# A change to a kernel

A Trainium2 kernel in Tile. Each change is traced through the code before it is run; then its result is given, and at the end why.

## The inputs

From the reference program:

~~~python
D_MODEL = 1024
BATCH = 1
SEQ = 256
DEPTH = 2
N_MIXERS = 2
N_HEADS = 16
HEAD_DIM = D_MODEL // N_HEADS
MOBA_BLOCK = 256
MOBA_TOPK = 3
Q_CHUNK = 32
ROPE_THETA = 10000.0
CONV_WIDTH = 3
D_FF = 2816
RMS_EPS = 1e-6
NEG_INF = -1e30
N_CONV_LAYERS = (DEPTH + 1) // 2
N_ATTN_LAYERS = DEPTH // 2
DEPTH_2 = 1
HEAD_DIM_2 = 64
Q_BLOCK = 128
EPS = 1e-6
NEG = -1e30
FORCE_SCORE = 1e4
SB_HEADS = 8
SB_W = SB_HEADS * HEAD_DIM_2
NSA_HEADS = 8
NSA_GROUPS = 2
NSA_HPG = NSA_HEADS // NSA_GROUPS
NSA_W = NSA_HEADS * HEAD_DIM_2
NSA_KV_W = NSA_GROUPS * HEAD_DIM_2
CMP_LEN = 32
CMP_STRIDE = 16
SEL_BLOCK = 64
SEL_TOPN = 4
WINDOW = 256
HGRN_HEADS = 4
HGRN_DK = 128
HGRN_DV = 128
HGRN_K_W = HGRN_HEADS * HGRN_DK
HGRN_V_W = HGRN_HEADS * HGRN_DV
HGRN_CHUNK = 64
N_BRANCH = 3
IN_SPLITS = (SB_W, SB_W, SB_W, NSA_W, 6 * NSA_KV_W, 3 * NSA_HEADS, HGRN_K_W, HGRN_K_W, HGRN_V_W, HGRN_V_W, N_BRANCH * D_MODEL)
IN_WIDTH = sum(IN_SPLITS)
PEER_HEADS = 8
PEER_NKEYS = 128
PEER_TOPK = 16
def setup_inputs(seed=0):
    out = dict(first_inputs(seed))
    for name, value in second_inputs(seed + 1).items():
        if name != "x":
            out[name + "_2"] = value
    return out
def setup_inputs(seed=0):
    import zlib
    import numpy as np
    out = dict(_drawn_inputs(seed))
    spreads = {}
    factors = {'ffn_norm': 3.174,
     'norm_mix_2': 6.92,
     'norm_ffn_2': 64.0,
     'nsa_cmp_pe_2': 31.928,
     'hgrn_norm_2': 24.224,
     'norm_final_2': 8.1}
    for name, (base, spread) in spreads.items():
        noise = np.random.default_rng([zlib.crc32(name.encode()), seed]).standard_normal(out[name].shape)
        drawn = base * np.exp(spread * noise) if base else spread * noise
        out[name] = jnp.asarray(drawn.astype(out[name].dtype))
    for name, factor in factors.items():
        out[name] = (out[name] * factor).astype(out[name].dtype)
    return out
~~~

## The kernel

This version passes the check below. Parts that the changes do not touch are left out, as marked.

~~~python
from collections import deque
from contextlib import ExitStack
import numpy as np
import concourse.bass as bass
import concourse.tile as tile
from concourse import mybir
from concourse._compat import with_exitstack
F32 = mybir.dt.float32
F32R = mybir.dt.float32r
BF16 = mybir.dt.bfloat16
I32 = mybir.dt.int32
U32 = mybir.dt.uint32
# ... lines 13 to 16 left out
P = 128
T = 256
D = 1024
NK = D // P
# ... lines 21 to 28 left out
def _weights(inp):
# ... lines 30 to 32 left out
    def cols(w, name, order, per=8):
        kpb = 8 // per
# ... lines 35 to 52 left out
    qk = [np.concatenate([64 * (4 * a + h) + 32 * x + half for h in range(4)]) for a in range(4) for x in range(2)]
# ... lines 54 to 63 left out
    hq, hf, hi, hg = (c[2840 + 512 * i:2840 + 512 * (i + 1)] for i in range(4))
# ... lines 65 to 106 left out
def _constants():
# ... lines 108 to 115 left out
    put("ident", np.eye(P))
# ... lines 117 to 124 left out
    put("sb_one", -np.ones((P, P)))
# ... lines 126 to 173 left out
class Stream:
    def __init__(self, nc, w, names, raw, hl, ahead=2):
        self.nc, self.w, self.names, self.raw, self.hl = nc, w, names, raw, hl
# ... lines 177 to 181 left out
            t = self.raw.tile([P, D], F32, name="raw")
# ... lines 183 to 185 left out
    def _split(self, upto):
        nc = self.nc
        while self.n_split < min(upto, len(self.names)):
            b = self.n_split
            self._load(b + RAW)
            raw = self.r.pop(b)
            hi = self.hl.tile([P, D], F32R, name="hi")
            lo = self.hl.tile([P, D], F32R, name="lo")
            nc.scalar.activation(hi, raw, AF.Copy)
# ... lines 195 to 197 left out
    def get(self, name):
# ... lines 199 to 202 left out
        return self.s.pop(b)
class K:
# ... lines 205 to 229 left out
    def bank(self):
        return self.ps.tile([P, 512], F32, name="bank", tag="bank", bufs=8)
    def later(self, fn, cost, key=None):
        self.queue.append((fn, cost, key))
    def pop(self):
        fn, cost, key = self.queue.popleft()
        fn()
        self.done.add(key)
        return cost
    def need(self, key):
        while key not in self.done:
            self.credit -= self.pop()
    def pump(self, credit):
        self.credit = min(self.credit + credit, 2 * credit)
        while self.credit > 0:
            if self.queue:
                self.credit -= self.pop()
            elif self.fill:
                try:
                    self.credit -= next(self.fill[0])
                except StopIteration:
                    self.fill.pop(0)
# ... lines 252 to 256 left out
    def mm3(self, out, wh, wl, xh, xl, start, stop):
        mm = self.nc.tensor.matmul
        mm(out, wh, xh, start=start, stop=False, skip_group_check=True)
        mm(out, wh, xl, start=False, stop=False, skip_group_check=True)
        mm(out, wl, xh, start=False, stop=stop, skip_group_check=True)
    def lin(self, name, nm, nk, xh, xl, kpb=1, hooks=None, need=None, credit=1.45):
        acc = [self.bank() for _ in range((nm + 1) // 2)]
        outs = [acc[m // 2][:, (m % 2) * T:(m % 2 + 1) * T] for m in range(nm)]
        for kb in range(nk // kpb):
            hi, lo = self.W.get(name)
            for j in range(kpb):
                k = kb * kpb + j
                if need:
                    self.need(need(k))
                for m in range(nm):
                    c = slice((j * nm + m) * P, (j * nm + m + 1) * P)
                    self.mm3(outs[m], hi[:, c], lo[:, c], xh(k), xl(k), k == 0 and m % 2 == 0, k == nk - 1)
            if hooks and kb in hooks:
                hooks[kb]()
            self.pump(credit)
        return acc
    def lin_tok(self, name, xh, xl, w=512, nch=2, hooks=None, credit=1.45):
        acc = [[self.bank() for _ in range(nch)] for _ in range(2)]
        for k in range(NK):
            hi, lo = self.W.get(name)
            for tt in range(2):
                ts = slice(tt * P, (tt + 1) * P)
                for ch in range(nch):
                    c = slice(ch * 512, ch * 512 + w)
                    o = acc[tt][ch][:, :w]
                    mm = self.nc.tensor.matmul
                    mm(o, xh(k)[:, ts], hi[:, c], start=k == 0, stop=False, skip_group_check=True)
                    mm(o, xl(k)[:, ts], hi[:, c], start=False, stop=False, skip_group_check=True)
                    mm(o, xh(k)[:, ts], lo[:, c], start=False, stop=k == NK - 1, skip_group_check=True)
            if hooks and k in hooks:
                hooks[k]()
            self.pump(credit)
        return acc
    def split(self, hi, lo, src):
        self.nc.scalar.activation(hi, src, AF.Copy)
        self.nc.vector.tensor_tensor(lo, src, hi.bitcast(F32), ALU.subtract)
    def residual(self, acc, g, hl=True, xh=None, xl=None):
        nc = self.nc
        xh, xl = (self.xh, self.xl) if xh is None else (xh, xl)
        sq = self.sq = self.sqp.tile([P, NK, T], F32, name="sq")
        self.serial += 1
        serial = self.serial
        def one(m):
# ... lines 305 to 307 left out
            if hl:
                nc.scalar.activation(xh[:, m], x, AF.Copy, scale=g[:, m:m + 1])
                nc.vector.scalar_tensor_tensor(xl[:, m], x, g[:, m:m + 1], xh[:, m].bitcast(F32), ALU.mult, ALU.subtract)
            nc.scalar.activation(sq[:, m], x, AF.Square)
        for m in range(NK):
            self.later(lambda m=m: one(m), 0.75, ("x", m, serial))
        return lambda k: ("x", k, serial)
    def rstd(self, sq=None, pool=None, width=D, cols=T, tag="rstd"):
        nc = self.nc
        mm = nc.tensor.matmul
        n = cols // P
        if sq is None:
            self.need(("x", NK - 1, self.serial))
            s = self.small.tile([P, cols], F32, name="ssum")
            nc.vector.tensor_reduce(s, self.sq.rearrange("p m t -> p t m"), AX.X, ALU.add)
            sq = [s]
        b = self.bank()
        for t in range(n):
            for m, s in enumerate(sq):
                mm(b[:, t:t + 1], s[:, t * P:(t + 1) * P], self.ones[:, 0:1], start=t == 0 and m == 0, stop=m == len(sq) - 1, skip_group_check=True)
        v = self.small.tile([P, 8], F32, name="rs_v")[:, :n]
        w = self.small.tile([P, 8], F32, name="rs_w")[:, :n]
        r = (pool or self.small).tile([P, 8], F32, name=tag + "_t")[:, :n]
        nc.scalar.activation(w, b[:, :n], AF.Sqrt, bias=self.eps, scale=1.0 / width)
        nc.vector.tensor_scalar(v, b[:, :n], 1.0 / width, EPS, ALU.mult, ALU.add)
        nc.vector.reciprocal(r, w)
        nc.vector.tensor_tensor(v, v, r, ALU.mult)
        nc.vector.tensor_tensor(v, v, r, ALU.mult)
# ... lines 336 to 350 stand in the diff
        raw = ctx.enter_context(tc.tile_pool(name="raw", bufs=RAW, reuse_waits="tile"))
        hl = ctx.enter_context(tc.tile_pool(name="hl", bufs=3, reuse_waits="tile"))
        self.ps = ctx.enter_context(tc.tile_pool(name="ps", bufs=1, space=PSUM))
        self.pp = pp
        self.x = pp.tile([P, NK, T], F32, name="x")
# ... lines 356 to 363 left out
        self.ident = self.con_load(pp, "ident")
        self.ones = pp.tile([P, P], F32, name="ones")
        nc.gpsimd.memset(self.ones, 1.0)
        self.eps = pp.tile([P, 1], F32, name="eps")
        nc.gpsimd.memset(self.eps, EPS)
        self.xh = pp.tile([P, NK, T], F32R, name="xh")
        self.xl = pp.tile([P, NK, T], F32R, name="xl")
        with ExitStack() as c1:
            self.small = c1.enter_context(tc.tile_pool(name="small", bufs=2, reuse_waits="tile"))
            self.sqp = c1.enter_context(tc.tile_pool(name="sqp", bufs=1, reuse_waits="tile"))
            need = self.residual(None, self.vec("mix0"))
            acc = self.short_conv(need)
            need = self.residual(acc, self.vec("ffn0"))
            acc = self.ffn("fw0", need)
            need = self.residual(acc, self.vec("mix1"))
            acc = self.moba(need)
            need = self.residual(acc, self.vec("ffn1"))
            acc = self.ffn("fw1", need)
            acc = self.hybrid(acc)
        self.peer(acc)
    def short_conv(self, need):
        nc, tc = self.nc, self.tc
        xh, xl = (lambda k: self.xh[:, k]), (lambda k: self.xl[:, k])
        with ExitStack() as c:
            p = c.enter_context(tc.tile_pool(name="sc", bufs=1, reuse_waits="tile"))
            p2 = c.enter_context(tc.tile_pool(name="sc2", bufs=2, reuse_waits="tile"))
            taps = self.taps(p, "scw")
            cv = p.tile([P, NK, T + 2], F32, name="cv")
            nc.vector.memset(cv[:, :, 0:2], 0.0)
            y = p.tile([P, NK, T], F32, name="y")
            yh = p.tile([P, NK, T], F32R, name="yh")
# ... lines 395 to 401 stand in the diff
                cs = p2.tile([P, T], F32, name="cs")
                nc.vector.tensor_tensor(cs, b[:, :T], st["r2"], ALU.mult)
                nc.vector.tensor_tensor(cv[:, j, 2:], b[:, T:], cs, ALU.mult)
                w = [taps[:, t * NK + j:t * NK + j + 1] for t in range(3)]
                nc.scalar.activation(y[:, j], cv[:, j, 2:T + 2], AF.Copy, scale=w[2])
                nc.vector.scalar_tensor_tensor(y[:, j], cv[:, j, 1:T + 1], w[1], y[:, j], ALU.mult, ALU.add)
                nc.vector.scalar_tensor_tensor(y[:, j], cv[:, j, 0:T], w[0], y[:, j], ALU.mult, ALU.add)
            def gate(j, b):
                t = p2.tile([P, T], F32, name="t")
                nc.vector.tensor_tensor(t, b, st["r"], ALU.mult)
# ... lines 412 to 418 stand in the diff
            for j in range(NK):
                self.later(lambda j=j, b=acc[j // 2][:, (j % 2) * T:(j % 2 + 1) * T]: gate(j, b), 1.1, ("y", j))
            return self.lin("sc_out", 8, NK, lambda k: yh[:, k], lambda k: yl[:, k], need=lambda k: ("y", k))
    def ffn(self, fw, need):
        nc, tc = self.nc, self.tc
        xh, xl = (lambda k: self.xh[:, k]), (lambda k: self.xl[:, k])
        with ExitStack() as c:
            p = c.enter_context(tc.tile_pool(name="ff", bufs=1, reuse_waits="tile"))
            p2 = c.enter_context(tc.tile_pool(name="ff2", bufs=3, reuse_waits="tile"))
            NE = 8
            taps = self.taps(p, fw)
            ee = [p.tile([P, 2, T + 2], F32, name=f"e{i}") for i in range(NE)]
            for e in ee:
                nc.gpsimd.memset(e[:, :, 0:2], 0.0)
            ah = p.tile([P, NFF, T], F32R, name="ah")
            al = p.tile([P, NFF, T], F32R, name="al")
# ... lines 435 to 441 stand in the diff
            def conv(j, a):
                e = ee[j % NE]
                if a == 0:
                    ys[j] = p2.tile([P, 2, T], F32, name="y")
                y = ys[j]
                w = [taps[:, o:o + 1] for o in ((t * 2 + a) * NFF + j for t in range(3))]
                nc.scalar.activation(y[:, a], e[:, a, 2:], AF.Copy, scale=w[2])
# ... lines 449 to 452 left out
            def act(j):
                y = ys.pop(j)
                s = p2.tile([P, T], F32, name="s")
                nc.vector.tensor_tensor(s, y[:, 0], y[:, 1], ALU.mult)
# ... lines 457 to 463 stand in the diff
                    j = 4 * g + q
                    for a in range(2):
                        self.later(lambda j=j, a=a: conv(j, a), 0.8)
                    self.later(lambda j=j: act(j), 0.67, (fw, j))
            return self.lin("down", 8, NFF, lambda k: ah[:, k], lambda k: al[:, k], need=lambda k: (fw, k))
    def moba(self, need):
        nc, tc = self.nc, self.tc
        xh, xl = (lambda k: self.xh[:, k]), (lambda k: self.xl[:, k])
        H = 16
        with ExitStack() as c:
            p = c.enter_context(tc.tile_pool(name="mo", bufs=1, reuse_waits="tile"))
            p2 = c.enter_context(tc.tile_pool(name="mo2", bufs=2, reuse_waits="tile"))
# ... lines 476 to 479 left out
            k = p.tile([P, 4, 2, T], F32, name="k")
            v = p.tile([P, 2, D], F32, name="v")
            pt = p.tile([P, H, 384], F32, name="pt")
            oh = p.tile([P, NK, T], F32R, name="oh")
# ... lines 484 to 490 stand in the diff
            def rope(dst, a, b, cs, sn):
                ps = b.rearrange("p (x t) -> p x t", x=2)
                t1 = p2.tile([P, 2, T], F32, name="t1")
                t2 = p2.tile([P, 2, T], F32, name="t2")
                nc.vector.tensor_tensor(t1, ps, st[cs][:, None, :].to_broadcast([P, 2, T]), ALU.mult)
                nc.vector.tensor_tensor(t2, ps, st[sn][:, None, :].to_broadcast([P, 2, T]), ALU.mult)
                nc.vector.tensor_tensor(dst[:, a, 0], t1[:, 0], t2[:, 1], ALU.subtract)
                nc.vector.tensor_tensor(dst[:, a, 1], t1[:, 1], t2[:, 0], ALU.add)
            def scores(h):
                b = self.bank()
# ... lines 501 to 503 left out
                for o, qs, ke in ((b[:, 0:128], slice(0, 128), 128), (b[:, 128:384], slice(128, 256), 256)):
                    for x in range(2):
                        nc.tensor.matmul(o, qa[:, x, qs], ka[:, x, 0:ke], start=first, stop=x == 1, skip_group_check=True,
                                         tile_position=(rs.start, 0))
                        first = False
                return self.softmax_neg(p2, b, causal[:, 128:], causal)
            def transposes(h, pr):
                b = self.bank()
                for i in range(3):
                    nc.tensor.transpose(b[:, i * P:(i + 1) * P], pr[:, i * P:(i + 1) * P], self.ident)
                nc.scalar.activation(pt[:, h], b[:, :384], AF.Copy)
            def heads():
                pr = {}
                for h in range(H + 2):
                    if h < H:
                        self.need(("rope", h // 8))
                        pr[h] = scores(h)
                    if h >= 2:
# ... lines 522 to 528 stand in the diff
                    else:
                        self.later(lambda a=2 * g + i - 2, b=acc[i]: rope(k, a, b, "ck", "sk"), 1.9)
                self.later(lambda: None, 0, ("rope", g))
                if g == 0:
                    self.fill.append(heads())
            acc = self.lin_tok("v", xh, xl)
            for tt in range(2):
                for ch in range(2):
                    nc.scalar.activation(v[:, tt, ch * 512:(ch + 1) * 512], acc[tt][ch], AF.Copy, scale=st["rt"][:, tt:tt + 1])
            self.drain()
            for t in range(NK):
                if t % 2 == 0:
                    b = self.bank()
                o = b[:, (t % 2) * T:(t % 2 + 1) * T]
                for a in range(2):
# ... lines 544 to 546 left out
                    nc.tensor.matmul(oo, v[:, 0, hs], pt[:, h, 0:256], start=t % 2 == 0, stop=False, skip_group_check=True,
                                     tile_position=(0, 64 * a))
                    nc.tensor.matmul(oo[:, 128:], v[:, 1, hs], pt[:, h, 256:384], start=False, stop=True, skip_group_check=True,
# ... lines 550 to 552 left out
            return self.lin("o", 8, NK, lambda k: oh[:, k], lambda k: ol[:, k])
    def softmax_neg(self, pool, b, m0, m1, gate=None):
        nc = self.nc
        t = pool.tile([P, 384], F32, name="sm_t")
        st = pool.tile([P, 4], F32, name="sm_s")
        for i, (cs, m) in enumerate(((slice(0, 128), m0), (slice(128, 384), m1))):
            nc.vector.tensor_tensor_reduce(t[:, cs], b[:, cs], m, 1.0, 3e38, ALU.add, ALU.min, st[:, i:i + 1])
            nc.scalar.activation(t[:, cs], t[:, cs], AF.Exp, bias=st[:, i:i + 1], scale=-1.0, accum_out=st[:, 2 + i:3 + i])
        r = pool.tile([P, 2], F32, name="sm_r")
        nc.vector.reciprocal(r, st[:, 2:4])
# ... lines 563 to 567 left out
    def hybrid(self, acc):
        nc, tc = self.nc, self.tc
        xh, xl = (lambda k: self.xh[:, k]), (lambda k: self.xl[:, k])
        with ExitStack() as c:
            p = c.enter_context(tc.tile_pool(name="hy", bufs=1, reuse_waits="tile"))
            g = p.tile([P, NK], F32, name="g12")
            nc.vector.tensor_tensor(g, self.vec("final1"), self.vec("mix2"), ALU.mult)
# ... lines 575 to 581 stand in the diff
                        x = self.x[:, m]
                        nc.vector.scalar_tensor_tensor(x, x, self.vec("final1", m), st["r1"], ALU.mult, ALU.mult)
# ... lines 584 to 591 stand in the diff
                nc.vector.tensor_scalar(st["r8"], st["r"], 0.125, None, ALU.mult)
                st["rm8"] = p.tile([P, T], F32, name="r12m8")
                nc.vector.tensor_scalar(st["rm8"], st["r"], -0.125, None, ALU.mult)
                st["rt"] = p.tile([P, 2], F32, name="rt12")
                nc.vector.tensor_tensor(st["rt"], rt, st["r1t"], ALU.mult)
            def evac(dst, acc, r):
                self.later(lambda: nc.vector.tensor_tensor(dst, acc.rearrange("p (a t) -> p a t", a=2),
                                                           st[r][:, None, :].to_broadcast([P, 2, T]), ALU.mult), 0.6)
            def evac_tok(dst, acc, w=512):
                for tt in range(2):
                    self.later(lambda tt=tt: nc.scalar.activation(dst[:, tt], acc[tt][:, :w], AF.Copy, scale=st["rt"][:, tt:tt + 1]), 0.5)
            def fill(gen):
# ... lines 604 to 610 stand in the diff
                evac((sb_q, sb_k)[i // 2][:, 2 * (i % 2):2 * (i % 2) + 2], acc[i], "r8" if i < 2 else "r")
            acc = self.lin("hfq", 8, NK, xh, xl)
            hf = p.tile([P, 4, T], F32, name="hf")
            hq = p.tile([P, 4, T], F32, name="hq")
            hk = p.tile([P, 4, T], F32, name="hk")
            for i in range(4):
                evac((hf, hq)[i // 2][:, 2 * (i % 2):2 * (i % 2) + 2], acc[i], "r")
            self.later(lambda: self.hgrn_gates(p, hf, hq, hk), 3.0)
            acc = self.lin_tok("sbv_hi", xh, xl)
            sb_v = ps.tile([P, 2, 512], F32, name="sb_v")
# ... lines 621 to 624 left out
            fill(self.stick_breaking(sb_q, sb_k, sb_v, ob["sb"], psb))
            acc = self.lin("nsa", 8, NK, xh, xl)
# ... lines 627 to 629 left out
            evac(ns_q[:, 0:2], acc[0], "rm8")
            evac(ns_q[:, 2:4], acc[1], "rm8")
            evac(ns_k, acc[2], "r")
            evac(ns_c, acc[3], "r")
            hgg = p.tile([P, 4, T], F32, name="hgg")
            ns_v = p.tile([P, 2, 280], F32, name="ns_v")
            ga = [self.bank() for _ in range(2)]
            ta = [self.bank() for _ in range(2)]
            for k in range(NK):
                hi, lo = self.W.get("mix")
                for m in range(4):
                    cs = slice(m * P, (m + 1) * P)
                    self.mm3(ga[m // 2][:, (m % 2) * T:(m % 2 + 1) * T], hi[:, cs], lo[:, cs], xh(k), xl(k), k == 0 and m % 2 == 0, k == NK - 1)
                for tt in range(2):
                    ts = slice(tt * P, (tt + 1) * P)
                    o, cs = ta[tt][:, :280], slice(512, 792)
                    nc.tensor.matmul(o, xh(k)[:, ts], hi[:, cs], start=k == 0, stop=False, skip_group_check=True)
                    nc.tensor.matmul(o, xl(k)[:, ts], hi[:, cs], start=False, stop=False, skip_group_check=True)
                    nc.tensor.matmul(o, xh(k)[:, ts], lo[:, cs], start=False, stop=k == NK - 1, skip_group_check=True)
                self.pump(1.45)
            for i in range(2):
                evac(hgg[:, 2 * i:2 * i + 2], ga[i], "r")
            evac_tok(ns_v, ta, 280)
            gate = p.tile([P, 2, 24], F32, name="gate")
            def gates():
                nc.scalar.activation(gate, ns_v[:, :, 256:280], AF.Sigmoid)
                sg = self.sqp.tile([P, 4, T], F32, name="hsg", tag="sq")
# ... lines 657 to 660 left out
            self.later(gates, 1.5)
# ... lines 662 to 664 left out
            for b in range(3):
                acc = self.lin("merge", 8, NK, xh, xl, credit=2.3)
                for i in range(4):
                    evac(gm[:, 8 * b + 2 * i:8 * b + 2 * i + 2], acc[i], "r")
# ... lines 669 to 673 left out
            def merge(b, i, acc):
# ... lines 675 to 679 left out
                if b == 2:
                    self.split(self.xh[:, 2 * i:2 * i + 2], self.xl[:, 2 * i:2 * i + 2], s)
            order = ("sb", "nsa", "hg")
            def part(b, i):
                o = 4 * (b % 2) + 2 * i
                self.split(self.xh[:, o:o + 2], self.xl[:, o:o + 2], ob[order[b]][:, 2 * i:2 * i + 2])
            for i in range(2):
                self.later(lambda i=i: part(0, i), 0.6, ("part", 0, i))
            for b, n in enumerate(order):
                if b < 2:
                    for i in range(2):
                        self.later(lambda i=i, b=b + 1: part(b, i), 0.6, ("part", b + 1, i))
                o = 4 * (b % 2)
                acc = self.lin("w_" + n, 8, 4, lambda k: self.xh[:, o + k], lambda k: self.xl[:, o + k], need=lambda k: ("part", b, k // 2))
                for i in range(4):
                    self.later(lambda b=b, i=i, a=acc[i]: merge(b, i, a), 1.2 if b else 0.6, ("m", b, i))
            acc = self.lin("w_out", 8, NK, xh, xl, need=lambda k: ("m", 2, k // 2))
# ... lines 697 to 704 left out
                        yield next(g)
                    except StopIteration:
                        gens.remove(g)
    def stick_breaking(self, q, k, v, ov, done):
# ... lines 709 to 715 stand in the diff
            one = self.con_load(p, "sb_one")
            mm = nc.tensor.matmul
            def part1(h):
                rs = slice(64 * (h % 2), 64 * (h % 2) + 64)
                qa, ka = q[rs, h // 2], k[rs, h // 2]
                z = self.bank()
                mm(z[:, 0:256], ka[:, 0:128], qa, start=True, stop=False, skip_group_check=True, tile_position=(rs.start, 0))
                mm(z[:, 256:384], ka[:, 128:256], qa[:, 128:256], start=False, stop=False, skip_group_check=True, tile_position=(rs.start, 0))
                e = p2.tile([P, 384], F32, name="sb_e")
# ... lines 725 to 727 left out
                sp = p2.tile([P, 3, P], F32, name="sb_sp")
# ... lines 729 to 731 left out
            def part2(h, z, sp):
                mm(z[:, 0:256], tri, sp[:, 0:2], start=False, stop=False, skip_group_check=True)
                mm(z[:, 128:256], one, sp[:, 2], start=False, stop=True, skip_group_check=True)
                mm(z[:, 256:384], tri, sp[:, 2], start=False, stop=True, skip_group_check=True)
                a = p2.tile([P, 384], F32, name="sb_a")
                nc.vector.tensor_tensor(a, z[:, :384], madd, ALU.add)
                nc.scalar.activation(a, a, AF.Exp)
                return a
            def part3(h, a):
                if h % 4 == 0:
                    self.sb_o = self.bank()
                o = self.sb_o[64 * (h % 2):64 * (h % 2) + 64, (h // 2 % 2) * T:(h // 2 % 2 + 1) * T]
                hs = slice(64 * h, 64 * h + 64)
                mm(o, v[:, 0, hs], a[:, 0:256], start=h // 2 % 2 == 0, stop=False, skip_group_check=True, tile_position=(0, 64 * (h % 2)))
                mm(o[:, 128:], v[:, 1, hs], a[:, 256:384], start=False, stop=True, skip_group_check=True, tile_position=(0, 64 * (h % 2)))
# ... lines 747 to 760 stand in the diff
        nc, tc = self.nc, self.tc
        mm = nc.tensor.matmul
        if True:
            p = c.enter_context(tc.tile_pool(name="ns", bufs=1, reuse_waits="tile"))
            p2 = c.enter_context(tc.tile_pool(name="ns2", bufs=2, reuse_waits="tile"))
# ... lines 766 to 775 left out
            for i in range(2):
# ... lines 777 to 781 left out
                b = self.bank()
                for l in range(32):
                    for g in range(2):
                        gs = slice(64 * g, 64 * g + 64)
                        mm(b[gs, 0:15], wc[gs, l], xpe[gs, l], start=l == 0, stop=l == 31, skip_group_check=True, tile_position=(64 * g, 64 * g))
# ... lines 787 to 792 left out
            b = self.bank()
            nc.tensor.transpose(b[:, :P], vrep.rearrange("p a c -> p (a c)"), self.ident)
# ... lines 795 to 799 left out
            for g in range(2):
                gs = slice(64 * g, 64 * g + 64)
                b = self.bank()[:, :T]
                for tt in range(2):
                    for i in range(4):
                        o = tt * P + 32 * i
                        mm(b[:, o:o + 32], q[gs, i, tt * P:(tt + 1) * P], kc[gs], start=tt + i == 0, stop=True, skip_group_check=True,
# ... lines 807 to 820 left out
            b = self.bank()
            for g in range(2):
                for tt in range(2):
                    nc.tensor.transpose(b[:, (2 * g + tt) * P:(2 * g + tt + 1) * P], pc[:, tt, g * P:(g + 1) * P], self.ident)
# ... lines 825 to 827 left out
            def load_bias(h):
                t = p2.tile([P, 256], F32, name="alibi")
# ... lines 830 to 832 left out
            def scores(h, br, al):
# ... lines 834 to 836 left out
                b = self.bank()
                mm(b[:, 0:128], qa[:, 0:128], ka[:, 0:128], start=True, stop=True, skip_group_check=True, tile_position=(64 * g, 0))
                mm(b[:, 128:384], qa[:, 128:256], ka, start=False, stop=True, skip_group_check=True, tile_position=(64 * g, 0))
                return self.softmax_neg(p2, b, al[:, 128:], al, gate=gate[:, :, 3 * h + 1 + br])
            def transposes(pr):
                b = self.bank()
                for i in range(3):
                    nc.tensor.transpose(b[:, i * P:(i + 1) * P], pr[:, i * P:(i + 1) * P], self.ident)
                pt = p2.tile([P, 384], F32, name="ptn")
                nc.scalar.activation(pt, b[:, :384], AF.Copy)
                return pt
            def pv(h, br, pt):
                g, i = h // 4, h % 4
                gs = slice(64 * g, 64 * g + 64)
                if br == 0 and g == 0 and i % 2 == 0:
                    self.ns_o = self.bank()
                o = self.ns_o[gs, (i % 2) * T:(i % 2 + 1) * T]
                vs = slice(128 * br + 64 * g, 128 * br + 64 * g + 64)
                mm(o, v[:, 0, vs], pt[:, 0:256], start=br == 0 and i % 2 == 0, stop=False, skip_group_check=True, tile_position=(0, 64 * g))
                mm(o[:, 128:], v[:, 1, vs], pt[:, 256:384], start=False, stop=False, skip_group_check=True, tile_position=(0, 64 * g))
                if br == 1:
                    cs = slice(32 * i, 32 * i + 32)
                    mm(o, vc[cs, gs], pcT[cs, g], start=False, stop=True, skip_group_check=True, tile_position=(32 * i, 64 * g))
                    if g == 1 and i % 2 == 1:
                        nc.vector.tensor_copy(ov[:, i - 1:i + 1], self.ns_o.rearrange("p (a t) -> p a t", a=2))
            s1, s2, al = {}, {}, {}
            for n in range(len(units) + 2):
                if n < len(units):
# ... lines 865 to 867 left out
                    s1[n] = scores(h, br, al[h])
                if 0 <= n - 1 < len(units):
                    s2[n - 1] = transposes(s1.pop(n - 1))
                if n >= 2:
                    pv(*units[n - 2], s2.pop(n - 2))
                yield 0.7
    def hgrn_gates(self, p, hf, hq, hk):
# ... lines 875 to 883 left out
        sg = self.sqp.tile([P, 4, T], F32, name="hsg", tag="sq")
# ... lines 885 to 892 left out
    def hgrn(self, c, q, k, lf, iv, gg, ov):
        nc, tc = self.nc, self.tc
        mm = nc.tensor.matmul
        if True:
            p = c.enter_context(tc.tile_pool(name="hg", bufs=1, reuse_waits="tile"))
# ... lines 898 to 901 left out
            for tt in range(2):
                b = self.bank()
                for h in range(4):
                    nc.tensor.transpose(b[:, h * P:(h + 1) * P], lf[:, h, tt * P:(tt + 1) * P], self.ident)
                self.split(lfh[:, tt], lfl[:, tt], b.rearrange("p (h k) -> p h k", h=4))
            yield 1.2
            osq = self.sqp.tile([P, 4 * T], F32, name="osq", tag="sq")
            x = p.tile([P, 8, 2, P], F32, name="hx")
            at = p.tile([P, 3, P], F32, name="hat")
            def front(h):
                for tt in range(2):
                    for l4 in range(2):
                        b = self.bank()
                        for n, lf in enumerate((lfh, lfl)):
                            if l4 == 0:
                                mm(b[:, 0:128], lf[:, tt, h], lev[:, tt * P:(tt + 1) * P], start=n == 0, stop=n == 1, skip_group_check=True)
                                mm(b[:, 128:512], lf[:, tt, h], lev[:, 256:640], start=False, stop=n == 1, skip_group_check=True)
                            else:
                                mm(b, lf[:, tt, h], lev[:, 640:1152], start=n == 0, stop=n == 1, skip_group_check=True)
# ... lines 921 to 931 left out
            def back(h):
                nc.gpsimd.memset(at, 0.0)
                for l in range(1, 9):
                    if l % 2:
                        b = self.bank().rearrange("p (l a t) -> p l a t", l=2, a=2)
                    for tt in range(2):
# ... lines 938 to 940 left out
                        if l < 8:
                            mm(o, x[:, l, tt], x[:, l, tt], start=first, stop=True, skip_group_check=True)
                        else:
                            mm(o, k[:, h, ts], q[:, h, ts], start=first, stop=True, skip_group_check=True)
# ... lines 945 to 948 left out
                b = self.bank()
                mm(b[:, :P], x[:, 0, 0], x[:, 0, 1], start=True, stop=True, skip_group_check=True)
                nc.vector.tensor_copy(at[:, 1], b[:, :P])
                yield 1.5
                b = self.bank()[:, :T]
                mm(b, iv[:, 0, h * P:(h + 1) * P], at[:, 0:2], start=True, stop=False, skip_group_check=True)
                mm(b[:, 128:], iv[:, 1, h * P:(h + 1) * P], at[:, 2], start=False, stop=True, skip_group_check=True)
                nc.scalar.activation(osq[:, h * T:(h + 1) * T], b, AF.Square)
                nc.vector.tensor_copy(ov[:, h], b)
                yield 0.4
            for h in range(4):
# ... lines 960 to 966 stand in the diff
    def peer(self, acc):
        nc, tc = self.nc, self.tc
        mm = nc.tensor.matmul
        HALF = P // 2
        with ExitStack() as c:
            pk = c.enter_context(tc.tile_pool(name="pk", bufs=1, reuse_waits="tile"))
# ... lines 973 to 979 left out
            hp0 = c.enter_context(tc.tile_pool(name="h0", bufs=1, reuse_waits="tile"))
            H[0] = hp0.tile([P, HALF, T], F32, name="H0")
            def u_phase(half, credit):
                for i in range(HALF):
                    if i % 2 == 0:
                        b = self.bank()
                    hi, lo = self.W.get("u")
                    o = b[:, (i % 2) * T:(i % 2 + 1) * T]
                    for k in range(NK):
                        if half == 0 and i == 0:
                            self.need(("h", k))
                        cs = slice(k * P, (k + 1) * P)
                        self.mm3(o, hi[:, cs], lo[:, cs], self.xh[:, k], self.xl[:, k], k == 0 and i % 2 == 0, k == NK - 1)
# ... lines 993 to 995 left out
            with ExitStack() as c2:
                rp = c2.enter_context(tc.tile_pool(name="rp", bufs=1, reuse_waits="tile"))
                self.small = self.sqp = rp
                qh = rp.tile([P, NK, T], F32R, name="qh")
                ql = rp.tile([P, NK, T], F32R, name="ql")
                qT = rp.tile([P, NK, T], F32, name="qT")
                sk = rp.tile([P, P], F32, name="sk")
                nc.gpsimd.dma_start(sk, self.a["sk"])
                g = self.vec("ffn2")
# ... lines 1005 to 1019 stand in the diff
                        st["r"][:, None, :].to_broadcast([P, 2, T]), ALU.mult), 0.6)
                self.later(lambda: self.fill.append(self.routing(qT, sk, ri, rj, rg)), 0)
                u_phase(0, 1.5)
                self.drain()
            hp1 = c.enter_context(tc.tile_pool(name="h1", bufs=1, reuse_waits="tile"))
            H[1] = hp1.tile([P, HALF, T], F32, name="H1")
            with ExitStack() as c3:
                gp = c3.enter_context(tc.tile_pool(name="gp", bufs=2, reuse_waits="tile"))
# ... lines 1028 to 1031 left out
                acc = [self.bank() for _ in range(4)]
                def parts(i):
                    s = i // 2 % 4 * 2
                    self.split(self.xh[:, s:s + 2], self.xl[:, s:s + 2], H[i // HALF][:, i % HALF:i % HALF + 2])
                parts(0)
                for i in range(P):
# ... lines 1038 to 1043 left out
                    for m in range(NK):
                        cs = slice(m * P, (m + 1) * P)
                        self.mm3(acc[m // 2][:, (m % 2) * T:(m % 2 + 1) * T], hi[:, cs], lo[:, cs], self.xh[:, s], self.xl[:, s],
                                 i == 0 and m % 2 == 0, i == P - 1)
                    self.pump(1.5)
        with ExitStack() as c:
# ... lines 1050 to 1056 stand in the diff
                if m % 2:
                    nc.sync.dma_start(self.out[:, m - 1:m + 1], y[:, m - 1:m + 1])
    def routing(self, qT, sk, ri, rj, rg):
        nc, tc = self.nc, self.tc
        mm = nc.tensor.matmul
        with ExitStack() as c:
            p = c.enter_context(tc.tile_pool(name="ro", bufs=1, reuse_waits="tile"))
            p2 = c.enter_context(tc.tile_pool(name="ro2", bufs=2, reuse_waits="tile"))
# ... lines 1065 to 1072 left out
            for tt in range(2):
                s = p2.tile([P, 8, 2, P], F32, name="ps_s")
                val = p.tile([P, 8, 2, 16], F32, name="val")
                idx = p.tile([P, 8, 2, 16], U32, name="idx")
                for a in range(2):
                    for h4 in range(2):
                        b = self.bank()
                        for h in range(4):
                            mm(b[:, h * P:(h + 1) * P], qT[64 * a:64 * a + 64, 4 * h4 + h, tt * P:(tt + 1) * P], sk[64 * a:64 * a + 64],
                               start=h == 0, stop=True, skip_group_check=True, tile_position=(64 * a, 0))
                        nc.scalar.activation(s[:, 4 * h4:4 * h4 + 4, a], b.rearrange("p (h k) -> p h k", h=4), AF.Copy)
# ... lines 1084 to 1159 left out
                b = self.bank()
                for n, t in enumerate((key[:, 0], key[:, 1], best)):
                    nc.tensor.transpose(b[:, n * P:(n + 1) * P], t.rearrange("p h s -> p (h s)"), self.ident)
# ... lines 1163 to 1172 left out
    def gates(self, pool, H, half, ri, rj, rg, iota):
# ... lines 1174 to 1176 left out
        for t8 in range(T // 8 + 1):
            if t8 < T // 8:
                ts = slice(8 * t8, 8 * t8 + 8)
                oj = pool.tile([P, 2, P, 4], BF16, name="oj")
                oi = pool.tile([P, 2, HALF, 4], BF16, name="oi", bufs=1)
# ... lines 1182 to 1189 left out
            if t8 < T // 8:
                b = self.bank().rearrange("p (t i) -> p t i", t=8)
                for t in range(8):
                    for n in range(3):
                        nc.tensor.matmul(b[:, t], oj[:, t // 4, :, t % 4], gi[:, n, t // 4, :, t % 4], start=t + n == 0, stop=n == 2, skip_group_check=True)
# ... lines 1195 to 1215 left out
~~~

## The check

Each version is built for the chip and then run in the instruction-level simulator with its race detector on. The run must end, and the outputs must be finite and agree with the reference within bounds. A version can fail by a data race, a semaphore race, a deadlock, NaN or inf, wrong values, a read of memory that it has not written, or a refusal by the build. The simulator fills memory that was never written with NaN and refuses most reads of bytes that still belong to an earlier tile. Tile gives a tile its slot at its first write; tiles of one tag take their slots in the order in which the code first writes them, while other ready work may be reordered; a deadlock over slots is found when the kernel is built.

## Change 1, to the kernel above

~~~diff
--- before.py
+++ after.py
@@ -336,15 +336,16 @@
         nc.vector.tensor_scalar(v, v, -0.5, 1.5, ALU.mult, ALU.add)
         nc.vector.tensor_tensor(r, r, v, ALU.mult)
         out = (pool or self.small).tile([P, cols], F32, name=tag)
-        for h in range(0, n, 4):
-            b = self.bank()
-            for t in range(h, min(h + 4, n)):
-                d = self.small.tile([P, P], F32, name="rs_d")
-                nc.vector.tensor_scalar(d, self.ident, r[:, t:t + 1], None, ALU.mult)
-                mm(b[:, (t - h) * P:(t - h + 1) * P], self.ones, d, start=t == h, stop=True, skip_group_check=True)
-            c = min(512, cols - h * P)
-            nc.scalar.activation(out[:, h * P:h * P + c], b[:, :c], AF.Copy)
-        return out, r
+        def spread():
+            for h in range(0, n, 4):
+                b = self.bank()
+                for t in range(h, min(h + 4, n)):
+                    d = self.small.tile([P, P], F32, name="rs_d")
+                    nc.vector.tensor_scalar(d, self.ident, r[:, t:t + 1], None, ALU.mult)
+                    mm(b[:, (t - h) * P:(t - h + 1) * P], self.ones, d, start=t == h, stop=True, skip_group_check=True)
+                c = min(512, cols - h * P)
+                nc.scalar.activation(out[:, h * P:h * P + c], b[:, :c], AF.Copy)
+        return out, r, spread
     def run(self):
         nc, tc, ctx = self.nc, self.tc, self.ctx
         pp = ctx.enter_context(tc.tile_pool(name="pp", bufs=1, reuse_waits="tile"))
@@ -395,7 +396,9 @@
             yl = p.tile([P, NK, T], F32R, name="yl")
             st = {}
             def stats():
-                st["r"], _ = self.rstd()
+                st["r"], _, st["spread"] = self.rstd()
+            def spread():
+                st["spread"]()
                 st["r2"] = self.small.tile([P, T], F32, name="r2")
                 nc.vector.tensor_tensor(st["r2"], st["r"], st["r"], ALU.mult)
             def conv(j, b):
@@ -412,7 +415,7 @@
                 nc.vector.tensor_tensor(y[:, j], t, y[:, j], ALU.mult)
                 self.split(yh[:, j], yl[:, j], y[:, j])
             for g in range(2):
-                acc = self.lin("sc_in", 8, NK, xh, xl, need=need, hooks={NK - 1: stats} if g == 0 else None)
+                acc = self.lin("sc_in", 8, NK, xh, xl, need=need, hooks={4: stats, 7: spread} if g == 0 else None)
                 for q in range(4):
                     self.later(lambda j=4 * g + q, b=acc[q]: conv(j, b), 1.5)
             acc = self.lin("sc_in", 8, NK, xh, xl)
@@ -435,7 +438,7 @@
             st = {}
             ys = {}
             def stats():
-                st["r"], _ = self.rstd()
+                st["r"], _, st["spread"] = self.rstd()
             def evac(j, b):
                 nc.vector.tensor_tensor(ee[j % NE][:, :, 2:], b.rearrange("p (a t) -> p a t", a=2),
                                         st["r"][:, None, :].to_broadcast([P, 2, T]), ALU.mult)
@@ -457,7 +460,7 @@
                 self.split(ah[:, j], al[:, j], s)
             for g in range(6):
                 n = 8 if g < 5 else 4
-                acc = self.lin("up" if n == 8 else "up4", n, NK, xh, xl, kpb=8 // n, need=need, hooks={NK - 1: stats} if g == 0 else None)
+                acc = self.lin("up" if n == 8 else "up4", n, NK, xh, xl, kpb=8 // n, need=need, hooks={4: stats, 7: lambda: st["spread"]()} if g == 0 else None)
                 for q in range(n // 2):
                     self.later(lambda j=4 * g + q, b=acc[q]: evac(j, b), 0.6)
                 for q in range(n // 2):
@@ -484,7 +487,10 @@
             ol = p.tile([P, NK, T], F32R, name="ol")
             st = {}
             def stats():
-                r, st["rt"] = self.rstd(pool=p, tag="mo_r")
+                st["r"], st["rt"], st["spread"] = self.rstd(pool=p, tag="mo_r")
+            def spread():
+                st["spread"]()
+                r = st["r"]
                 for nm, tab, s in (("cq", cos, -0.125), ("sq", sin, -0.125), ("ck", cos, 1.0), ("sk", sin, 1.0)):
                     st[nm] = p.tile([P, T], F32, name=nm)
                     nc.vector.scalar_tensor_tensor(st[nm], tab, s, r, ALU.mult, ALU.mult)
@@ -522,7 +528,7 @@
                         transposes(h - 2, pr.pop(h - 2))
                     yield 0.7
             for g in range(2):
-                acc = self.lin("qk", 8, NK, xh, xl, need=need, hooks={NK - 1: stats} if g == 0 else None)
+                acc = self.lin("qk", 8, NK, xh, xl, need=need, hooks={4: stats, 7: spread} if g == 0 else None)
                 for i in (0, 2, 1, 3):
                     if i < 2:
                         self.later(lambda a=2 * g + i, b=acc[i]: rope(q, a, b, "cq", "sq"), 1.9)
@@ -575,7 +581,9 @@
             need = self.residual(acc, g)
             st = {}
             def stats1():
-                st["r1"], st["r1t"] = self.rstd(tag="r1")
+                st["r1"], st["r1t"], st["spread"] = self.rstd(tag="r1")
+            def spread1():
+                st["spread"]()
                 self.serial += 1
                 for m in range(NK):
                     def one(m=m):
@@ -584,8 +592,11 @@
                         nc.scalar.activation(self.sq[:, m], x, AF.Square)
                     self.later(one, 0.4, ("x", m, self.serial))
             def stats2():
-                r, rt = self.rstd(tag="r2")
+                st["r2"], st["r2t"], st["spread"] = self.rstd(tag="r2")
                 self.dump("xf", self.x)
+            def spread2():
+                st["spread"]()
+                r, rt = st["r2"], st["r2t"]
                 st["r"] = p.tile([P, T], F32, name="r12")
                 nc.vector.tensor_tensor(st["r"], r, st["r1"], ALU.mult)
                 st["r8"] = p.tile([P, T], F32, name="r128")
@@ -604,7 +615,7 @@
                 self.later(lambda: self.fill.append(gen), 0)
             psb = ExitStack()
             ps = psb.enter_context(tc.tile_pool(name="psb", bufs=1, reuse_waits="tile"))
-            acc = self.lin("sbqk", 8, NK, xh, xl, need=need, hooks={2: stats1, 7: stats2})
+            acc = self.lin("sbqk", 8, NK, xh, xl, need=need, hooks={1: stats1, 3: spread1, 6: stats2, 7: spread2})
             sb_q = ps.tile([P, 4, T], F32, name="sb_q")
             sb_k = ps.tile([P, 4, T], F32, name="sb_k")
             for i in range(4):
@@ -709,7 +720,7 @@
         nc, tc = self.nc, self.tc
         with ExitStack() as c:
             p = c.enter_context(tc.tile_pool(name="sb", bufs=1, reuse_waits="tile"))
-            p2 = c.enter_context(tc.tile_pool(name="sb2", bufs=2, reuse_waits="tile"))
+            p2 = c.enter_context(tc.tile_pool(name="sb2", bufs=3, reuse_waits="tile"))
             m01 = self.con_load(p, "sb_m01")
             madd = self.con_load(p, "sb_add")
             tri = self.con_load(p, "sb_tri")
@@ -747,14 +758,15 @@
                 if h % 4 == 3:
                     t = h // 4 * 2
                     nc.vector.tensor_copy(ov[:, t:t + 2], self.sb_o.rearrange("p (a t) -> p a t", a=2))
+            self.tc.keep_in_program_order(nc.scalar.preload_act_table_set("natural_log_exp_and_others"))
             s1, s2 = {}, {}
-            for h in range(10):
+            for h in range(12):
                 if h < 8:
                     s1[h] = part1(h)
-                if 0 <= h - 1 < 8:
-                    s2[h - 1] = part2(h - 1, *s1.pop(h - 1))
                 if 0 <= h - 2 < 8:
-                    part3(h - 2, s2.pop(h - 2))
+                    s2[h - 2] = part2(h - 2, *s1.pop(h - 2))
+                if 0 <= h - 4 < 8:
+                    part3(h - 4, s2.pop(h - 4))
                 yield 0.9
         done.close()
     def nsa(self, c, q, k, xc, v, gate, ov):
@@ -960,7 +972,10 @@
                 yield from front(h)
                 yield from back(h)
             self.dump("o_hg", ov)
-            r, _ = self.rstd([osq], p, P, 4 * T, "hr")
+            r, _, spread = self.rstd([osq], p, P, 4 * T, "hr")
+            yield 0.3
+            yield 0.0
+            spread()
             nc.vector.tensor_tensor(gg, gg, r.rearrange("p (h t) -> p h t", h=4), ALU.mult)
             nc.vector.tensor_tensor(ov, ov, gg, ALU.mult)
             yield 3.0
@@ -1005,15 +1020,17 @@
                 need = self.residual(acc, g, xh=qh, xl=ql)
                 st = {}
                 def stats():
-                    st["r"], _ = self.rstd()
+                    st["r"], _, st["spread"] = self.rstd()
                     self.dump("x2a", self.x)
+                def spread():
+                    st["spread"]()
                     for m in range(NK):
                         def one(m=m):
                             t = self.sq[:, m]
                             nc.vector.scalar_tensor_tensor(t, self.x[:, m], g[:, m:m + 1], st["r"], ALU.mult, ALU.mult)
                             self.split(self.xh[:, m], self.xl[:, m], t)
                         self.later(one, 0.75, ("h", m))
-                acc = self.lin("peer_q", 8, NK, lambda k: qh[:, k], lambda k: ql[:, k], need=need, hooks={3: stats})
+                acc = self.lin("peer_q", 8, NK, lambda k: qh[:, k], lambda k: ql[:, k], need=need, hooks={2: stats, 5: spread})
                 for i in range(4):
                     self.later(lambda i=i, b=acc[i]: nc.vector.tensor_tensor(
                         qT[:, 2 * i:2 * i + 2], b.rearrange("p (a t) -> p a t", a=2),
@@ -1050,7 +1067,8 @@
             self.small = self.sqp = c.enter_context(tc.tile_pool(name="fin", bufs=1, reuse_waits="tile"))
             need = self.residual(acc, None, hl=False)
             need and self.need(need(NK - 1))
-            r, _ = self.rstd([self.sq[:, m] for m in range(NK)])
+            r, _, spread = self.rstd([self.sq[:, m] for m in range(NK)])
+            spread()
             y = self.small.tile([P, NK, T], F32, name="y")
             for m in range(NK):
                 nc.vector.scalar_tensor_tensor(y[:, m], self.x[:, m], self.vec("final2", m), r, ALU.mult, ALU.mult)
~~~

### Trace

**1. The diff in order.**
- `rstd`: the broadcast loop becomes a closure `spread()`. It touches a second bank, `rs_d`, and `out`, whose first write now comes later. Three values are returned.
- `short_conv`: hooks {4: stats, 7: spread}; `r2` moves into `spread`.
- `ffn`: the same hooks, with a lambda at 7.
- `moba`: the `cq/sq/ck/sk` tables move into `spread`; `st["r"]` is a new key.
- `hybrid`: hooks {1, 3, 6, 7}; new keys `st["r2"]`, `st["r2t"]`, `st["spread"]`.
- `stick_breaking`: `sb2` bufs 2 to 3, an activation-table preload, 12 trips, distances 2 and 4.
- `hgrn`: two yields between statistics and `spread()`.
- `peer`: hooks {2, 5}; the last `rstd` calls `spread()` at once.

**2. `rstd` return arity.** The printed callers are short_conv, ffn, moba, stats1, stats2, hgrn, peer stats and the final one. Each unpacks three values. Left-out lines cannot be checked for another caller.

**3. Who writes `out` before it is read?** `out[:, h*P:h*P+c]` is written only in `spread`. For cols=256, n=2: one trip, c=512-limited to 256, so columns 0..255 are filled. For cols=1024, n=8: h=0 and 4, c=512 each, all 1024 columns. In `short_conv`, conv is queued after `lin` returns, and hook 7 ran inside that `lin`, before its last pump. `ffn` is alike: `evac` is queued after the call, `nk//kpb` = 8, so kb=7 exists. In `moba` the rope items are queued after `lin`; `st["rt"]` is the [P,n] tile `r`, complete in the first part. Final: `spread()` precedes the multiply by `r`.

**4. Does a hook at 4 read squares not yet queued out?** `rstd` starts with `self.need(("x", NK - 1, self.serial))`. At kb=4 the lin has popped x0..x4; this call pops x5..x7, then reduces `self.sq`. Popping x5..x7 early also writes xh[5..7], which k=5..7 read later. In program order the writes come first.

**5. Hybrid chain.** kb=1: stats1 pops all eight old-serial items and makes r1. kb=3: spread1 fills `out`, raises `serial`, and queues `one(m)` with new keys; these write x and `self.sq[:, m]`. The reduce over `sq` was issued at kb=1, and Tile orders that WAR. The lin's own `need` uses the captured old serial, whose keys are in `done`. kb=6: stats2 needs ("x",7,new), then reduces. `st["spread"]` is overwritten only after spread1 has run. kb=7: spread2 reads r2, r2t, r1, r1t. Tags `r1`, `r1_t`, `r2_t` in `small` (bufs=2) each have one tile in this phase. Tag `r2` is shared with short_conv's tile, two in total, both [P,T]. `sb` evacs are queued afterwards, so `r`, `r8` and `rm8` exist.

**6. `self.small` is looked up when `spread` runs.** Could the pool have closed? short_conv, ffn, moba and hybrid spreads run inside their own lin, in c1. In peer both calls see `rp`. There bufs=1: `rs_d` for t=1 waits for the matmul that read t=0, which needs nothing later. The hgrn spread runs inside the generator; whether the left-out drain finishes it before c1 closes is not visible, but its following uses of `gg` and `ov` are needed by `part(2, i)` in the same function.

**7. Banks at the hooks.** During `lin`, four banks are accumulators. The previous four are read by residual items, all popped by stats. The statistics bank is read by the Sqrt and the `tensor_scalar` and then free; the spread bank follows later. Peak is 4+1, plus any not-yet-run residual readers, which need no later bank. The spread group starts with `start=t == h` in its own bank, so no other group's bits are cleared.

**8. Stick breaking by hand.** h=0: part1(0). h=1: part1(1). h=2: part1(2), part2(0). h=4: part1(4), part2(2), part3(0). h=7: part1(7), part2(5), part3(3). h=9: part2(7), part3(5). h=11: part3(7). All eight heads pass each part once; pops match keys. Copies to `ov` occur at part3(3) and part3(7).

**9. Slots of `sb2`.** At part1(h), sp of h-2, h-1 and h are live: three, with bufs=3. At part2(h-2), `sb_a` of h-4, h-3 and h-2 are live: three. Both fit exactly. With two, `sp_2` would wait on part2(0), which comes after it but does not depend on it. `sb_e` is no harder, though lines 725 to 727 and 729 to 731 are left out.

**10. Could banks deadlock here?** Live at part1(h): z of h-2, h-1, h (3), `sb_o` (1), and the running lin's accumulators (4): eight, the limit. `sb_o` is replaced at h=8, after its copy at h=7, so only one exists. z_h is released by part2(h), which asks for no new bank. Older accumulators leave through queued evacs, and `pump` serves the queue before fill; those evacs need no later bank. At the mix loop, ga/ta may ask for a ninth bank; nsa evacs free four without depending on it. No cycle forms.

**11. z open across yields.** `start=True` in part1 clears z's bank only; the lin writes other banks. part2 adds with `start=False` onto set bits, since columns 256:384 were written once by the first step. Adding onto them later by two trips changes nothing.

**12. Preload.** `natural_log_exp_and_others` holds both exp and ln, by the Trainium skill's page on activation LUTs, and the same page says that a load is put before every activation that needs one. So a preload cannot leave a function without its table. Pinning it asks Scalar work before it to go first, such as evacs, whose inputs all come earlier. The exact behaviour of `keep_in_program_order` is not in the printed lines.

**13. Space.** `sb2` gains at least 3 x 1536 B = 4.5 KiB per partition. The total cannot be formed. The ns and hg pools, opened later, hold large tiles (`hx` alone is 8 KiB), so the sb phase does not look like the peak. The longer generator (10.8 against 9.0 credit) keeps `psb` open a little longer; a pool opened meanwhile is not seen.

**14. hgrn yields.** `osq` is read by the statistics matmuls before the yields. `yield 0.0` subtracts nothing and `pump` loops on. The nsa steps that may run between do not touch `r` or `hr_t`. After `spread()`, `r` has all 1024 columns before the `gg` multiply.

**15. Peer.** hook 2 makes statistics and hook 5 spreads and queues `("h", m)`; `u_phase` needs those keys later. `sq` is overwritten after its reduce, and `self.xh` is not read by this lin, which uses qh/ql.

**16. Weighing.** No ordered read precedes its writer. The riskiest new access is the third live z bank beside `sb_o` and four accumulators; `s2[h - 2] = part2(h - 2, *s1.pop(h - 2))` releases it with no later bank needed. What remains is the unseen space total and the preload call. The forecast is a pass.

Verdict before the run: it passes the check (chance of passing: 84 in 100).

### Result

The version passed the check.

## Why change 1 passed

A near version deadlocked:

~~~text
DeadlockException: Deadlock detected!
Tile alibi_9580 (needed by I-9581, InstDMACopy from kernel.py::846) is waiting for a slot of tag 'alibi' (without tag= or offset=, a tile's tag is its name) of pool 'ns2' (bufs=2); all of that tag's slots are held by alibi_9295, alibi_9439.
Tile bank_7782 (needed by I-7785, InstMatmult from kernel.py::345) is waiting for a slot of tag 'bank' (without tag= or offset=, a tile's tag is its name) of pool 'ps' (bufs=8); all of that tag's slots are held by bank_7384, bank_7385, bank_7386, bank_7387, bank_7718, bank_7719, bank_7720, bank_7721.
[cut]
~~~

From that version to this one:

~~~diff
--- before.py
+++ after.py
@@ -616,13 +616,10 @@
             psb = ExitStack()
             ps = psb.enter_context(tc.tile_pool(name="psb", bufs=1, reuse_waits="tile"))
-            acc = self.lin("sbqk", 8, NK, xh, xl, need=need, hooks={2: stats1, 4: spread1, 7: lambda: self.later(stats2, 0.5)})
+            acc = self.lin("sbqk", 8, NK, xh, xl, need=need, hooks={1: stats1, 3: spread1, 6: stats2, 7: spread2})
             sb_q = ps.tile([P, 4, T], F32, name="sb_q")
             sb_k = ps.tile([P, 4, T], F32, name="sb_k")
-            sbacc = acc
-            def sb_evac():
-                spread2()
-                for i in range(4):
-                    evac((sb_q, sb_k)[i // 2][:, 2 * (i % 2):2 * (i % 2) + 2], sbacc[i], "r8" if i < 2 else "r")
-            acc = self.lin("hfq", 8, NK, xh, xl, hooks={1: sb_evac})
+            for i in range(4):
+                evac((sb_q, sb_k)[i // 2][:, 2 * (i % 2):2 * (i % 2) + 2], acc[i], "r8" if i < 2 else "r")
+            acc = self.lin("hfq", 8, NK, xh, xl)
             hf = p.tile([P, 4, T], F32, name="hf")
             hq = p.tile([P, 4, T], F32, name="hq")
~~~

The tightest place is the chain from `spread2` to the evacuations of the `sbqk` accumulators. Those evacuations read `st["r8"]` and `st["r"]`, which `spread2` makes after `st["spread"]()` has put its broadcast matmul into one more bank. In this version `hooks={1: stats1, 3: spread1, 6: stats2, 7: spread2}` emits that matmul inside the `sbqk` lin. Only that lin's four accumulators then stay open, because `stats1` has forced out the residual items that read the previous four. The next lin asks for its four banks afterwards.

The near version ran `spread2()` in `sb_evac`, hook 1 of `hfq`. By then `hfq` had first-written its own four accumulators. The message fits: `bank_7782`, needed by `InstMatmult` at `kernel.py::345`, finds eight slots held. Counting the after side of the `rstd` hunk makes that line the `mm` in `spread`, if the near version numbers alike. The holders, two runs of four, are likely the `sbqk` banks (`bank_7384` to `bank_7387`) and the `hfq` banks (`bank_7718` to `bank_7721`). The first four are freed only by evacuations that need this matmul. The second four are written before it, still need their remaining k steps, and are freed only by evacuations that read `st["r"]`, which also needs this matmul. The `alibi` wait is likely downstream.

The deciding rule, slots taken at first write in code order within a tag, comes from the stated check; the eight comes from `bufs=8`.

On a chip. No chip run of this version is shown, and a pass in the simulator leaves that open.

The trace in hindsight. The forecast was right. Step 7 decided it: four accumulators plus one at each hook. It did not say that `spread2` must precede the next lin's banks, and step 10's "those evacs need no later bank" holds for `sbqk` only because of hook 7.

Step 4 is false in "has popped x0..x4; this call pops x5..x7": `self.pump(credit)` pops too. From zero credit, which is not printed, x0 to x7 are all out after kb=3. Step 5's "stats1 pops all eight old-serial items" is false: kb=0 already needed x0, so at most seven remain.

Steps 9, 10, 13 and 14 rested partly on left-out lines; step 12 on a guess about pinning. The pass settles the space total, the preload's acceptance and the bank supply during stick breaking, for this build.

To carry over. When a broadcast that needs its own PSUM bank is moved along a stream of matmuls, check that it is emitted before the next accumulators fill the last of the eight slots, if the older accumulators' evacuation depends on it.
